# A change to a kernel

A Trainium2 kernel in raw Bass. Each change is traced through the code before it is run; then its result is given, and at the end why.

## The inputs

From the reference program:

~~~python
D_MODEL = 1024
BATCH = 1
SEQ = 256
DEPTH = 2
GRID_W = 64
CTX_LEN = 256
HEAD_DIM = 64
MIX_W = D_MODEL
Q_BLOCK = 128
ROPE_THETA = 10000.0
DIFF_HEADS = MIX_W // 2 // (2 * HEAD_DIM)
DIFF_QK = DIFF_HEADS * 2 * HEAD_DIM
DIFF_V = DIFF_HEADS * 2 * HEAD_DIM
GQA_HEADS = MIX_W // 2 // HEAD_DIM
GQA_KV_HEADS = max(1, GQA_HEADS // 4)
GQA_GROUP = GQA_HEADS // GQA_KV_HEADS
GQA_Q = GQA_HEADS * HEAD_DIM
GQA_KV_W = GQA_KV_HEADS * HEAD_DIM
AB_Q = DIFF_QK + GQA_Q
AB_KV = DIFF_QK + DIFF_V + 2 * GQA_KV_W
AB_OUT = DIFF_V + GQA_Q
WINDOW = 128
WIN_HEADS = MIX_W // 2 // HEAD_DIM
WIN_KV_HEADS = max(1, WIN_HEADS // 4)
WIN_GROUP = WIN_HEADS // WIN_KV_HEADS
WIN_Q = WIN_HEADS * HEAD_DIM
WIN_KV_W = WIN_KV_HEADS * HEAD_DIM
NA_HEADS = MIX_W // 2 // HEAD_DIM
NA_W = NA_HEADS * HEAD_DIM
NA_ROWS_MAX = 8
NA_COLS = 16
CD_Q = WIN_Q + NA_W
CD_KV = 2 * WIN_KV_W + 2 * NA_W
CD_OUT = WIN_Q + NA_W
N_GROUPS = 4
EXPERTS_PER_GROUP = 8
TOP_K_IN_GROUP = 2
MOE_BLOCK = 128
def setup_inputs(seed=0):
    out = dict(first_inputs(seed))
    for name, value in second_inputs(seed + 1).items():
        if name != "x":
            out[name + "_2"] = value
    return out
def setup_inputs(seed=0):
    import zlib
    import numpy as np
    out = dict(_drawn_inputs(seed))
    spreads = {}
    factors = {'mod_b': 5.454,
     'diff_lambda': 7.594,
     'diff_subln_g': 52.28,
     'gqa_qk_g': 63.425,
     'cd_w_out': 4.265,
     'win_sink': 40.815,
     'na_rpb': 51.881,
     'moe_b_group': 64.0,
     'moe_b_router': 54.472,
     'attn_sinks_2': 8.0}
    for name, (base, spread) in spreads.items():
        noise = np.random.default_rng([zlib.crc32(name.encode()), seed]).standard_normal(out[name].shape)
        drawn = base * np.exp(spread * noise) if base else spread * noise
        out[name] = jnp.asarray(drawn.astype(out[name].dtype))
    for name, factor in factors.items():
        out[name] = (out[name] * factor).astype(out[name].dtype)
    return out
~~~

## The kernel

This version passes the check below. Parts that the changes do not touch are left out, as marked.

~~~python
from contextlib import ExitStack
import numpy as np
import concourse.bass as bass
from concourse import mybir
ALU = mybir.AluOpType
ACT = mybir.ActivationFunctionType
AX = mybir.AxisListType
F32 = mybir.dt.float32
I32 = mybir.dt.int32
U32 = mybir.dt.uint32
P = 128
D = 1024
KC = D // P
TS = 256
HD = 64
DEPTH = 2
NE = 32
CAP = 64
FH = 512
RING = 6
NBLK = 48
FFN = 2816
FC = FFN // P
ALPHA = (2.0 * DEPTH) ** 0.25
SCALE = HD ** -0.5
NEG = -1e30
LAM_INIT = 0.2
CONSTS = {}
def build_consts():
    parts, at = [], 0
    def add(name, a):
        nonlocal at
        a = np.asarray(a, np.float32).reshape(P, -1)
        CONSTS[name] = (at, a.shape[1])
        parts.append(a)
        at += a.shape[1]
    p = np.arange(P)
    add("ident", np.eye(P))
    add("ones", np.ones((P, P)))
    add("mean_d", np.full((P, P), 1.0 / D))
    add("minus_mean_d", np.full((P, P), -1.0 / D))
    add("mean_p", np.full((P, P), 1.0 / P))
    add("mean_h", (p[:, None] // HD == p[None, :] // HD) / HD)
    add("before", p[:, None] < p[None, :])
    other = np.where(p % HD < HD // 2, p + HD // 2, p - HD // 2)
    add("swap", p[:, None] == other[None, :])
    t = np.arange(TS)
    inv = 10000.0 ** (-np.arange(HD // 4, dtype=np.float32) / np.float32(HD // 4))
    inv = inv.astype(np.float32)
    ang = np.concatenate([(t // 64).astype(np.float32)[:, None] * inv, (t % 64).astype(np.float32)[:, None] * inv], -1)
    cos, sin = np.cos(ang).T, np.sin(ang).T
    add("cos", np.tile(cos, (4, 1)))
    add("sin", np.concatenate([-sin, sin, -sin, sin], 0))
    q = (np.arange(2)[None, :] * P + p[:, None])[:, :, None]
    k = np.arange(TS)[None, None, :]
    col0 = np.clip(q % 64 - 8, 0, 48)
    add("iota", np.tile(np.arange(CAP), (P, 1)))
    add("pick_side", (p[:, None] % 32 == np.arange(2)[None, :]))
    add("place", np.tile(np.arange(34), (P, 1)))
    add("place_after", np.tile(np.arange(-1, 34), (P, 1)))
    add("falling", np.tile([4, 3, 2, 1], (P, 1)))
    add("filled", np.tile(np.arange(8) * CAP, (P, 1)))
    add("expert", p[:, None])
    add("both_halves", (p[:, None] % 64 == np.arange(36)[None, :]))
    add("eps_ln", np.full((P, 1), 1e-5))
    add("eps_rms", np.full((P, 1), 1e-6))
    add("near", np.where(np.abs(q - k) <= 128, 0.0, NEG))
    add("nbhd", np.where((k % 64 >= col0) & (k % 64 < col0 + 16), 0.0, NEG))
    add("swa", np.where((q - k >= 0) & (q - k < 128), k - q, NEG))
    add("causal", np.where(q - k >= 0, k - q, NEG))
    return np.ascontiguousarray(np.concatenate(parts, 1))
CONST_ARRAY = build_consts()
def program(nc, A, out):
    stack = ExitStack()
    with stack:
        def sb(name, shape, dt=F32):
            return stack.enter_context(nc.sbuf_tensor(name, shape, dt))
        sems = {}
        def sem(name):
            if name not in sems:
                sems[name] = stack.enter_context(nc.semaphore(name))
            return sems[name]
        def dram(name, shape, dt=F32):
            return nc.dram_tensor(name, shape, dt, kind="Internal").ap()
        NT = NE + 2
        ring = sb("ring", [P, RING, 4096])
        h = sb("h", [P, 2, KC, TS])
        a = sb("a", [P, 2, KC, TS])
        W = sb("W", [P, 15872])
        cst = sb("cst", [P, CONST_ARRAY.shape[1]])
        mods = sb("mods", [P, DEPTH, 6 * KC, 2])
        modb = sb("modb", [P, DEPTH, 6 * KC])
        lng = sb("lng", [P, 4, KC])
        lnb = sb("lnb", [P, 4, KC])
        lng2 = sb("lng2", [P, 4, KC])
        lnb2 = sb("lnb2", [P, 4, KC])
# ... lines 97 to 111 left out
        PS = stack.enter_context(nc.psum_tensor("PS", [P, 8, 512], F32))
        Xd = dram("slot_in_dram", [(NBLK + 13) * CAP, D])
        Yd = dram("slot_out_dram", [(NBLK + 10) * CAP, D])
        Bd = dram("rpb_dram", [7, 8, 64, 64])
        def C(name):
            o, n = CONSTS[name]
            return cst[:, o:o + n]
        def CR(name, n):
            return C(name).rearrange("p (t k) -> p t k", t=n)
        ident = C("ident")
        def carve(at, *shape):
            n = int(np.prod(shape))
            v = W[:, at:at + n]
            names = "abcd"[:len(shape)]
            if len(shape) > 1:
                v = v.rearrange(f"p ({' '.join(names)}) -> p {' '.join(names)}",
                                **{names[i]: shape[i] for i in range(len(shape) - 1)})
            return v
        tiles = []
        def cols(name, w, n0, n=512):
            tiles.append((name, lambda r, n=n: r[:, 0:KC * n].rearrange("p (c n) -> p c n", c=KC),
                          w[:, n0:n0 + n].rearrange("(c p) n -> p c n", p=P)))
        def rows(name, w, k0, k=512):
            c = k // P
            tiles.append((name, lambda r, c=c: r[:, 0:c * D].rearrange("p (c n) -> p c n", c=c),
                          w[k0:k0 + k, :].rearrange("(c p) n -> p c n", p=P)))
        EARLY = 6
# ... lines 139 to 176 left out
        SEG = [0, seg_start[0], seg_start[1], len(tiles)]
        def slot_of(seq):
            g = 0 if seq < SEG[1] else 1 if seq < SEG[2] else 2
            k = seq - SEG[g]
            return g, seq % RING, seq // RING + 1, k
        def loaded(slot):
            return sem(f"tile_loaded_{slot}")
        def moe_loaded(l, s, which):
            return sem(f"expert_{which}_loaded_{l}_{s}")
        def expert_bufs(l, s):
            r0 = SEG[l + 1] % RING
            if s < 2:
                three = [ring[:, (r0 + 3 * s + k) % RING, :] for k in range(3)]
            else:
                three = [a[:, :, :, :].rearrange("p s c t -> p (s c t)"), W[:, 7680:11776], W[:, 0:4096]]
            return [t.rearrange("p (c n) -> p c n", c=4 if k == 2 else KC) for k, t in enumerate(three)]
        def place(base, p):
            return slice(base + p, base + p + 1) if isinstance(p, int) else bass.ds(p + base, 1)
        used = {}
        def engine_loop(eng, start, end):
            return nc.Fori(start, end, engines=[eng.engine], hint_back_edge=True)
        class Chain:
            def __init__(self, eng, name):
                self.eng, self.sem, self.n = eng, sem(name), 0
            def __call__(self, ins):
                self.n += 1
                ins.then_inc(self.sem, 1)
                self.eng.wait_ge(self.sem, self.n)
            def mark(self, ins):
                self.n += 1
                ins.then_inc(self.sem, 1)
                return self.n
            def wait(self, n):
                self.eng.wait_ge(self.sem, n)
        stage_count = {}
        def end_stage(eng, name):
            stage_count[name] = stage_count.get(name, 0) + 1
            eng.drain().then_inc(sem("stage_ended"), 1)
            eng.wait_ge(sem("stage_ended"), 4 * stage_count[name])
# ... lines 216 to 218 left out
        def row_bank(l, j):
            return PS[:, 7 if l else 3 if j >= 4 else 2 + j % 2, 0:P]
        def mods_bank(l, j):
            return PS[:, 6 if j >= EARLY else 7, 0:P] if l else PS[:, 3, 0:P] if j >= 4 else PS[:, 4 + j % 2, 0:P]
# ... lines 223 to 227 left out
        V = carve(9216, 4, 512)
        VS = carve(11264, 4, P)
        TMP = 11776
# ... lines 231 to 236 left out
        def proj_list(l):
            L = []
            def feat(tile, m, dst, n, rms=None, rope=False):
                L.append(dict(tile=tile, kind="f", m=m, dst=dst, n=n, rms=rms, rope=rope))
            def toks(tile, c0, n, dst, nt=4):
                for t in range(nt):
                    L.append(dict(tile=tile, kind="t", c0=c0, n=n, tt=t, dst=dst[:, t, 0:n], rms=None, rope=False))
# ... lines 244 to 264 left out
        PROJ = [proj_list(0), proj_list(1)]
        BANKS = dict(proj0=3, proj1=4)
# ... lines 267 to 284 left out
        def front_list():
            L = []
            def feat(tile, dst, count=4):
                for m in range(count):
                    L.append(dict(tile=tile, kind="f", c0=m * P, dst=dst[:, m, :]))
            def toks(tile, c0, n, dst):
                for t in range(2):
                    L.append(dict(tile=tile, kind="t", c0=c0, n=n, tt=t, dst=dst[:, t, :]))
# ... lines 293 to 304 left out
        FRONT = front_list()
        LEAD = 7
        SLOTS = len(FRONT) - LEAD
        S_PS, T_PS, V_PS, D_PS = (0, 1), (2, 3), (4, 5), (6, 7)
        Sm2 = carve(11776, 2, 2, TS)
        PT2 = carve(12800, 2, 512)
        def pairs_of(l):
            U = []
# ... lines 313 to 330 left out
        PAIRS = [pairs_of(l) for l in range(DEPTH)]
        NP_ = len(PAIRS[0])
# ... lines 333 to 336 left out
        ATT = TMP
        Pm = carve(ATT, 2, 2, 512)
        PT = carve(ATT + 2048, 2, 2, 512)
# ... lines 340 to 343 left out
        def halves(k):
            return slice(HD * k, HD * k + HD)
        def pair_units(stage):
            U = []
            def add(q, k, n, v, out, diff=False, mask=None, sinks=None, raw=None):
                U.append(dict(q=[q[halves(i)] for i in range(2)], k=[k[halves(i)] for i in range(2)], n=n, v=v, out=out,
                              diff=diff, mask=mask, sinks=sinks, raw=raw))
# ... lines 351 to 375 left out
        UNITS = {s: pair_units(s) for s in ("att0", "att1")}
        NDIFF = 16
        mod_rows_at = {i: j for j, i in enumerate((1, 4, 7, 10, 13, 16))}
        subln_at = {23 + m: m for m in range(4)}
        def quad(base, v):
            return small[:, base + 2 * (v % 4):base + 2 * (v % 4) + 2]
        def hv(T, c, buf=None):
            b = h if buf is None else buf
            return b[:, :, c, :] if T == 512 else b[:, 0, c, :]
        X = dict(xrow=carve(0, 4, D), xr=carve(4096, 512), xT=carve(4608, KC, CAP), hid=carve(5632, 512),
                 sil=carve(6144, 512), hidT=carve(6656, 4, CAP), ysb=carve(6912, 512), LT=carve(6912, 512),
                 y1=carve(0, 4, D), y2=carve(7680, 4, D))
        wgr = carve(12800, KC, CAP)
        rb = 13312
        R = {}
# ... lines 391 to 397 left out
        NI, BI, EI = 0, 34, 69
        def proj_total(L):
            nr, np_ = sum(e["rms"] is not None for e in L), sum(e["rope"] for e in L)
            return dict(mm=len(L), evacuated=len(L), squared=nr, stat=nr, root=nr, normed=nr, rotated=np_, roped=np_)
        def att_total(s):
            u = len(UNITS[s])
            return dict(scores=u, max=u, exp=u, probs=u, transposed=u, turned=u, pv=u, out=u)
        TAIL = dict(mm=0, gated=0, z=KC, squared=KC, summed=0, squares=0, stats=2, roots=3, var=1,
                    near=4, centred=4, scaled=KC, normed=KC)
        LN = dict(mm=KC, gated=0, z=KC, squared=KC, summed=KC - 1, squares=KC - 2, stats=2, roots=2, var=1,
                  near=2, centred=KC - 2, scaled=KC, normed=KC)
        FAMILIES = {
# ... lines 410 to 421 left out
        def sig(tag, what):
            return sem(f"{family[tag]}_{what}")
        def at(tag, what, v):
            base = 0
            for t, totals in FAMILIES[family[tag]]:
                if t == tag:
                    return sig(tag, what), base + v
                base += totals[what]
        LN_ORDER = {s: (6, 7, 0, 1, 2, 3, 4, 5) if s[0] == "d" else tuple(range(KC)) for s in
                    ("mix0", "mix1", "mix2_0", "mix2_1", "down_0", "down_1")}
        LN_T = {s: 512 if s == "mix0" else TS for s in LN_ORDER}
        def ln_bufs(tag):
            T, b = LN_T[tag], 6656 if tag in ("mix0", "mix1") else 11776
            return {k: carve(b + i * T, T) for i, k in enumerate(("sum6", "sum7", "sq6", "msq", "std"))}
        def ln_square(tag, p):
            return carve(14848 + (p % 2) * 512, LN_T[tag])
        def tail_bufs(s):
            return {k: carve(4096 + 768 * s + 256 * i, TS) for i, k in enumerate(("msq", "std", "minus_mean"))}
        def tail_square(c):
            return carve(14848 + 256 * c if c < 4 else 11776 + 256 * (c - 4), TS)
        def tail_bank(s, c):
            return PS[:, 4 * s + c // 2, c % 2 * TS:c % 2 * TS + TS]
# ... lines 444 to 450 left out
        def wide(ap, T):
            return ap.rearrange("p (s t) -> p s t", s=2) if T == 512 else ap
        @block.tensor
        def _(pe):
            taken, held = [0], []
            def take(name):
                seq = taken[0]
                assert tiles[seq][0] == name, (tiles[seq][0], name)
                held.append(seq)
                g, slot, n, _ = slot_of(seq)
                pe.wait_ge(loaded(slot), 16 * n)
                taken[0] += 1
                return tiles[seq][1](ring[:, slot, :])
            def release(s, v, newest=False):
                used[held.pop(-1 if newest else 0)] = (s, v)
# ... lines 466 to 481 left out
            def modulation_turn(l, j):
                pe.wait_ge(sem("mod_row_copied"), 12 * l + j + 1)
                if l == 0 and 2 <= j < 4:
                    pe.wait_ge(sem("mod_taken"), j - 1)
                if l and j >= EARLY:
                    pe.wait_ge(sem("mod_taken"), 12 * l + j)
                pe.transpose(mods_bank(l, j), (late_row if l and j >= EARLY else mrow)[:, j % 2, :], ident)\
                  .then_inc(sem("mods_mm"), 1)
# ... lines 490 to 495 left out
            def project(tag, L, tile_name, x, wide):
# ... lines 497 to 499 left out
                def stats(g):
                    nonlocal n_rms
                    if g >= 0 and L[g]["rms"] is not None:
                        pe.wait_ge(*at(tag, "squared", n_rms + 1))
                        if n_rms >= 2:
                            pe.wait_ge(*at(tag, "root", n_rms - 1))
                        pe.matmul(PS[:, 4 + n_rms % 2, 0:512], C("mean_h"), sq_b[:, n_rms % 2, :],
                                  start=True, stop=True).then_inc(sig(tag, "stat"), 1)
                        n_rms += 1
                def rotate(g):
                    nonlocal n_rope
                    if g >= 0 and L[g]["rope"]:
                        pe.wait_ge(*at(tag, "evacuated", g + 1))
                        if L[g]["rms"] is not None:
                            pe.wait_ge(*at(tag, "normed", sum(x["rms"] is not None for x in L[:g + 1])))
                        if n_rope >= 2:
                            pe.wait_ge(*at(tag, "roped", n_rope - 1))
                        pe.matmul(PS[:, 6 + n_rope % 2, 0:TS], C("swap"), L[g]["dst"][:, 0:TS],
                                  start=True, stop=True).then_inc(sig(tag, "rotated"), 1)
                        n_rope += 1
                for g, e in enumerate(L):
# ... lines 521 to 524 left out
                    for c in range(KC):
# ... lines 526 to 529 left out
                        if e["kind"] == "f":
                            T = e["n"]
# ... lines 532 to 578 left out
            def attention(stage):
                U = UNITS[stage]
# ... lines 581 to 633 left out
            def out_proj(tag, tile_name, T, x):
                for g in range(KC):
                    if g % 4 == 0:
                        w = take(tile_name)
                    if g >= 6:
                        pe.wait_ge(*at(tag, "z", g - 5))
                    for c in range(KC):
                        mm = pe.matmul(PS[:, g % 6, 0:T], w[:, c, (g % 4) * P:(g % 4) * P + P], x[:, c, 0:T],
                                       start=(c == 0), stop=(c == KC - 1))
                    mm.then_inc(sig(tag, "mm"), 1)
                    if g % 4 == 3:
                        release(*at(tag, "mm", g + 1))
# ... lines 646 to 723 left out
            def tail_turn(l, tt):
                pe.wait_ge(sem("mixed"), 4 * l + tt + 1)
                for c in range(KC):
                    mm = pe.transpose(tail_bank(tt // 2, c)[:, tt % 2 * P:tt % 2 * P + P], X["y1"][:, tt, c * P:c * P + P], ident)
                    if c % 2:
                        mm.then_inc(sem("moe_back"), 1)
# ... lines 730 to 743 left out
            def tail_centre(tag, s):
                pe.wait_ge(*at(tag, "roots", 2))
                for c in range(4, KC):
                    pe.matmul(tail_bank(s, c), ident, h[:, s, c, :], start=True, stop=False)
                    pe.matmul(tail_bank(s, c), ident, tail_bufs(s)["minus_mean"], start=False, stop=True)\
                      .then_inc(sig(tag, "centred"), 1)
            def moe(l):
                T = 512 if l == 0 else TS
# ... lines 752 to 763 left out
                def turn_rows(k):
                    hf, tt = divmod(k, nt)
                    if k >= 3:
                        pe.wait_ge(sem("rows_copied"), r1 + k - 2)
                    for c in range(4):
                        mm = pe.transpose(PS[:, 4 + k % 3, c * P:c * P + P],
                                          a[:, tt // 2, 4 * hf + c, (tt % 2) * P:(tt % 2) * P + P], ident)
                    mm.then_inc(sem("rows_turned"), 1)
# ... lines 772 to 812 left out
                def turn_block():
                    for c in range(4):
                        mm = pe.transpose(PS[:, 0, c * P:c * P + P], X["xr"][:, c * P:c * P + P], ident)
                    mm.then_inc(sem(f"x_turned{l}"), 1)
# ... lines 817 to 820 left out
                def one_expert(s, at, use):
                    w1, w3, w2 = expert_bufs(l, s)
                    n = pe.value_load(tab_i[0:1, place(NI, at)], min_val=1, max_val=8)
                    b0 = pe.value_load(tab_i[0:1, place(BI + 1, at)], min_val=0, max_val=NBLK + 1)
                    ins_at, outs_at = (32 * use, 16 * use) if isinstance(use, int) else (pe.snap(use * 32), pe.snap(use * 16))
                    pe.wait_ge(moe_loaded(l, s, "in"), ins_at)
                    pe.sem_inc(sem("engine_step"), 1)
                    with engine_loop(pe, 0, n) as k:
# ... lines 829 to 833 left out
                        for hf in range(2):
                            n0 = 256 * hf
                            for c in range(KC):
                                x = X["xT"][:, 2 * (c % 4) + c // 4, :]
                                pe.matmul(PS[0:CAP, 2 + hf, 0:256], x, w1[:, c, n0:n0 + 256], start=(c == 0),
                                          stop=(c == KC - 1), skip_group_check=True)
                                mm = pe.matmul(PS[CAP:P, 2 + hf, 0:256], x, w3[:, c, n0:n0 + 256], start=(c == 0),
                                               stop=(c == KC - 1), skip_group_check=True)
                            mm.then_inc(sem(f"w13_half{l}" if hf == 0 else f"w13_done{l}"), 1)
                        def turn_hidden(hf):
                            pe.wait_ge(sem(f"hidden{l}"), halves_done[hf])
                            pe.sem_inc(sem("engine_step"), 1)
                            for c in (2 * hf, 2 * hf + 1):
                                t = pe.transpose(PS[:, 4 + hf, c * CAP:c * CAP + CAP], X["hid"][0:CAP, c * P:c * P + P],
                                                 ident[0:CAP, 0:CAP])
                            t.then_inc(sem(f"hidden_turned{l}"), 1)
                        turn_hidden(0)
# ... lines 851 to 858 left out
                        for hf in range(2):
                            pe.wait_ge(sem(f"hidden_ready{l}"), halves_done[hf])
                            pe.sem_inc(sem("engine_step"), 1)
                            for c in (2 * hf, 2 * hf + 1):
                                for h2 in range(2):
                                    mm = pe.matmul(PS[h2 * CAP:h2 * CAP + CAP, 6, :], X["hidT"][:, c, :],
                                                   w2[:, c, h2 * 512:h2 * 512 + 512], start=(c == 0), stop=(c == 3),
                                                   skip_group_check=True)
# ... lines 867 to 962 left out
        def _(act):
# ... lines 964 to 990 left out
                def bias_in(t, r):
                    for kr in range(4):
                        act.dma_start(rpbT[64 * r:64 * r + 64, t, :, 64 * kr:64 * kr + 64],
                                      Bd[kr - (2 * t + r) + 3].rearrange("h q k -> q h k")).then_inc(sem("rpb_loaded"), 16)
# ... lines 995 to 1001 left out
                def root(g):
                    nonlocal n_rms
                    if g >= 0 and L[g]["rms"] is not None:
                        act.wait_ge(*at(tag, "stat", n_rms + 1))
                        if n_rms >= 2:
                            act.wait_ge(*at(tag, "normed", n_rms - 1))
                        act.activation(rs_b[:, n_rms % 2, :], PS[:, 4 + n_rms % 2, :], ACT.Sqrt, bias=C("eps_rms"))\
                           .then_inc(sig(tag, "root"), 1)
                        n_rms += 1
# ... lines 1011 to 1039 left out
            def attention(stage):
                U = UNITS[stage]
# ... lines 1042 to 1082 left out
                def evacuate(g):
                    e = FRONT[g]
                    act.wait_ge(*at(tag, "mm", g + 1))
                    n = TS if e["kind"] == "f" else e["n"]
                    act.activation(e["dst"], PS[:, D_PS[g % 2], 0:n], ACT.Copy).then_inc(sig(tag, "evacuated"), 1)
# ... lines 1088 to 1132 left out
                        act.wait_ge(*at(tag, "z", g - 1))
                    for s in range(T // TS):
                        ins = act.activation(carve(13824 + (g % 2) * 512 + s * TS, TS), PS[:, g % 6, s * TS:s * TS + TS],
                                             ACT.Copy, scale=mods[:, l, 2 * KC + g, s:s + 1])
                    ins.then_inc(sig(tag, "gated"), 1)
                    if g:
                        ln_squared(tag, g - 1)
            def ln_squared(tag, p):
                T = LN_T[tag]
                act.wait_ge(*at(tag, "z", p + 1))
                if p >= 2:
                    act.wait_ge(*at(tag, "squares", max(1, p - 2)))
                act.activation(wide(ln_square(tag, p), T), hv(T, LN_ORDER[tag][p]), ACT.Square)\
                   .then_inc(sig(tag, "squared"), 1)
            def layernorm(tag, gain, bias):
                T, B = LN_T[tag], ln_bufs(tag)
                if tag not in ("mix0", "mix1"):
                    act.activation(small[:, 49:50], C("eps_ln"), ACT.Sqrt)
                for p in range(KC - 1 if tag in ("mix0", "mix1") else 0, KC):
                    ln_squared(tag, p)
                act.wait_ge(*at(tag, "stats", 1))
                act.activation(B["msq"], PS[:, 6, 0:T], ACT.Square).then_inc(sig(tag, "roots"), 1)
                act.wait_ge(*at(tag, "var", 1))
                act.activation(B["std"], B["msq"], ACT.Sqrt, bias=C("eps_ln")).then_inc(sig(tag, "roots"), 1)
                for c in range(KC):
                    act.wait_ge(*at(tag, "scaled", c + 1))
                    act.activation(hv(T, c), hv(T, c), ACT.Identity, scale=gain[:, c:c + 1], bias=bias[:, c:c + 1])\
                       .then_inc(sig(tag, "normed"), 1)
            def tail_weight(l, tt):
                act.wait_ge(sem(f"y_gathered_{tt}"), 32 * (l + 1))
                act.activation(X["y1"][:, tt, :], X["y1"][:, tt, :], ACT.Copy, scale=w12[:, 0, tt:tt + 1])\
                   .then_inc(sem("weighted"), 1)
            def tail_squares(tag, s, chunks):
                for c in chunks:
                    act.wait_ge(*at(tag, "z", c + 1))
                    act.activation(tail_square(c), h[:, s, c, :], ACT.Square).then_inc(sig(tag, "squared"), 1)
            def tail_norm(tag, l, s):
                B = tail_bufs(s)
                act.wait_ge(*at(tag, "stats", 1))
                act.activation(B["msq"], tail_bank(s, 0), ACT.Square).then_inc(sig(tag, "roots"), 1)
                act.activation(B["minus_mean"], tail_bank(s, 0), ACT.Copy, scale=-1.0).then_inc(sig(tag, "roots"), 1)
                act.wait_ge(*at(tag, "var", 1))
                act.activation(B["std"], B["msq"], ACT.Sqrt, bias=C("eps_ln")).then_inc(sig(tag, "roots"), 1)
                for c in range(KC):
                    act.wait_ge(*at(tag, "scaled", c + 1))
                    act.activation(h[:, s, c, :], h[:, s, c, :], ACT.Identity, scale=lng[:, 2 * l + 1, c:c + 1],
                                   bias=lnb[:, 2 * l + 1, c:c + 1]).then_inc(sig(tag, "normed"), 1)
            def moe(l):
                T = 512 if l == 0 else TS
                nt = T // P
                if l == 0:
                    act.wait_ge(sem("blocks_zeroed"), 16 * 13)
                act.wait_ge(sem("logit_rows"), 2 * l + 1)
                act.activation(X["LT"][:, 0:T], PS[:, 2, 0:T], ACT.Copy).then_inc(sem("logit_rows_copied"), 1)
                r1 = 0 if l == 0 else 8
                for k in range(2 * nt):
                    hf, tt = divmod(k, nt)
                    act.wait_ge(sem("rows_turned"), r1 + k + 1)
                    act.activation(X["xrow"][:, tt, hf * 512:hf * 512 + 512], PS[:, 4 + k % 3, :], ACT.Copy)\
                       .then_inc(sem("rows_copied"), 1)
                act.wait_ge(sem("group_max"), l + 1)
                act.activation(R["ge"][:, 0:nt, :], R["ge"][:, 0:nt, :], ACT.Exp).then_inc(sem("group_exp"), 1)
                act.wait_ge(sem("pair_diff"), l + 1)
                act.activation(R["f"][:, 2, 0:nt], R["f"][:, 2, 0:nt], ACT.Exp).then_inc(sem("pair_exp"), 1)
                act.wait_ge(sem("routed"), l + 1)
                def rows_in(row):
                    for q in range(2):
                        act.dma_start(X["xr"][q * CAP:q * CAP + CAP, :], Xd[row, q * 512:q * 512 + 512])\
                           .then_inc(sem(f"xr_landed{l}"), 16)
                def block_in():
                    act.activation(X["xT"], PS[:, 0, :].rearrange("p (c t) -> p c t", c=KC), ACT.Copy)\
                       .then_inc(sem(f"x_ready{l}"), 1)
                act.wait_ge(sem("x_scattered"), 128 if l == 0 else 192)
                rows_in(slice(0, CAP))
                act.wait_ge(sem("outs_zeroed"), 16 * (NBLK * CAP // 256))
                act.wait_ge(sem(f"x_turned{l}"), 1)
                block_in()
                rows_in(slice(CAP, 2 * CAP))
                triples = act.value_load(np_i[0:1, 0:1], min_val=2, max_val=11)
                def one_expert(s, at, use):
                    act.activation(small[:, 48:49], C("eps_ln"), ACT.Silu)
                    n = act.value_load(tab_i[0:1, place(NI, at)], min_val=1, max_val=8)
                    b0 = act.value_load(tab_i[0:1, place(BI + 1, at)], min_val=0, max_val=NBLK + 1)
                    with engine_loop(act, 0, n) as k:
                        j1 = act.snap(b0 + k + 1)
                        j2 = act.snap(b0 + k + 2)
                        stored = act.snap((b0 + k + 1) * 32)
                        for hf in range(2):
                            n0 = 256 * hf
                            act.wait_ge(sem(f"w13_done{l}" if hf else f"w13_half{l}"), j2 if hf else j1)
                            act.sem_inc(sem("engine_step"), 1)
                            act.activation(X["sil"][CAP:P, n0:n0 + 256], PS[0:CAP, 2 + hf, 0:256], ACT.Silu)\
                               .then_inc(sem(f"silu{l}"), 1)
                        act.wait_ge(sem(f"x_turned{l}"), j2)
                        act.sem_inc(sem("engine_step"), 1)
                        block_in()
                        rows_in(bass.ds(b0 * CAP + k * CAP + 2 * CAP, CAP))
                        act.wait_ge(sem(f"y_stored{l}"), stored)
                        act.sem_inc(sem("engine_step"), 1)
                        act.wait_ge(sem(f"w2_done{l}"), j2)
                        act.sem_inc(sem("engine_step"), 1)
                        act.activation(X["ysb"], PS[:, 6, :], ACT.Copy).then_inc(sem(f"y_copied{l}"), 1)
                        act.wait_ge(sem(f"y_copied{l}"), j2)
                        act.sem_inc(sem("engine_step"), 1)
                        for h2 in range(2):
                            act.dma_start(Yd[bass.ds(b0 * CAP + k * CAP, CAP), h2 * 512:h2 * 512 + 512],
                                          X["ysb"][h2 * CAP:h2 * CAP + CAP, :]).then_inc(sem(f"y_stored{l}"), 16)
                if l:
                    for s in range(2):
                        one_expert(s, s, 1)
                with engine_loop(act, 0, triples) as i:
                    for q in range(3):
                        if l:
                            one_expert((q + 2) % 3, i * 3 + (q + 2), i + (2 if q else 1))
                        else:
                            one_expert(q, i * 3 + q, i + 1)
                final = act.value_load(tab_i[0:1, bass.ds(triples * 3 + BI + 2 * l, 1)], min_val=0, max_val=NBLK + 1)
                extent = act.value_load(tab_i[0:1, bass.ds(triples * 3 - 1 + 2 * l, 1)], min_val=1, max_val=8)
                act.wait_ge(sem(f"y_stored{l}"), act.snap((final + extent + 1) * 32))
                act.sem_inc(sem("engine_step"), 1)
                act.sem_inc(sem("y_all"), 1)
                act.wait_ge(sem(f"xr_landed{l}"), act.snap((final + extent + 2) * 32))
                act.sem_inc(sem("engine_step"), 1)
                end_stage(act, "act")
                act.activation(small[:, 49:50], C("eps_ln"), ACT.Sqrt)
                tail_weight(l, 0)
                tail_weight(l, 1)
                tail_squares(f"moe{l}_0", 0, range(0, 4))
                if l == 0:
                    tail_weight(l, 2)
                tail_squares(f"moe{l}_0", 0, range(4, KC))
                if l == 0:
                    tail_weight(l, 3)
                tail_norm(f"moe{l}_0", l, 0)
            project("proj0", PROJ[0], (kraw, kT[:, 4:6, :], 512))
            attention("att0")
            gated("mix0", 0, 512)
            layernorm("mix0", lng[:, 0, :], lnb[:, 0, :])
            moe(0)
            project("proj1", PROJ[1], (kraw, kT[:, 4:6, :], 512), rpb=True)
            attention("att1")
            gated("mix1", 1, TS)
            layernorm("mix1", lng[:, 2, :], lnb[:, 2, :])
            moe(1)
            for l in range(DEPTH):
                front(l)
                tag = f"branch_{l}"
                act.wait_ge(*at(f"front_{l}", "evacuated", len(FRONT)))
                for b in range(3):
# ... lines 1282 to 1295 left out
        def _(dve):
# ... lines 1297 to 1300 left out
            def take_mod_tile(l, j):
                dve.wait_ge(sem("mods_mm"), 12 * l + j + 1)
                part = mods_bank(l, j).rearrange("p (j r) -> p j r", r=32)[:, :, 0:2]
                bias = modb[:, l, 4 * j:4 * j + 4].unsqueeze(2).to_broadcast([P, 4, 2])
                o = mods[:, l, 4 * j:4 * j + 4, :]
                if j // 2 in (1, 4):
                    ins = dve.scalar_tensor_tensor(out=o, in0=part, scalar=1.0, in1=bias, op0=ALU.add, op1=ALU.add)
                else:
                    ins = dve.tensor_tensor(o, part, bias, ALU.add)
                ins.then_inc(sem("mod_taken"), 1)
            def copy_mod_row(l, j):
                dve.wait_ge(sem("mod_rows"), 12 * l + j + 1)
                if j >= 2:
                    dve.wait_ge(sem("mods_mm"), 12 * l + j - 1)
                dve.tensor_copy((late_row if l and j >= EARLY else mrow)[:, j % 2, :], row_bank(l, j)).then_inc(sem("mod_row_copied"), 1)
# ... lines 1316 to 1321 left out
            def modulate(l, shift, T, tag=None):
                for c in range(KC):
                    if tag:
                        dve.wait_ge(*at(tag, "normed", c + 1))
                    for s in range(T // TS):
                        ins = dve.tensor_scalar(a[:, s, c, :], h[:, s, c, :], mods[:, l, (shift + 1) * KC + c, s:s + 1],
                                                mods[:, l, shift * KC + c, s:s + 1], ALU.mult, ALU.add)
                    if shift == 3:
                        ins.then_inc(sem("a_ready"), 1)
                    else:
                        ins.then_inc(sem("first_a_ready"), 1)
# ... lines 1333 to 1404 left out
            def attention(stage):
                U = UNITS[stage]
# ... lines 1407 to 1463 left out
                def finish(v):
                    u, b = U[v], 2 * (v % 2)
                    dve.wait_ge(*at(tag, "exp", v + 1))
                    total, inverse = small[:, 16 + b:18 + b], small[:, 32 + b:34 + b]
                    if u["sink"]:
                        link(dve.tensor_tensor(total, total, small[:, 24 + b:26 + b], ALU.add))
                    link(dve.reciprocal(inverse, total))
                    for i in range(2):
                        p = Sm2[:, v % 2, i, 0:u["n"]]
                        ins = dve.tensor_scalar(p, p, inverse[:, i:i + 1], None, ALU.mult)
                    ins.then_inc(sig(tag, "probs"), 1)
# ... lines 1475 to 1510 left out
            def residual(tag, T, gated):
                if gated:
                    dve.memset(wgr[:, :, 36:CAP], 0.0).then_inc(sem("router_cleared"), 1)
                B = ln_bufs(tag)
                for p, g in enumerate(LN_ORDER[tag]):
# ... lines 1516 to 1537 left out
            def layernorm(tag):
                T, B = LN_T[tag], ln_bufs(tag)
                def near(c):
                    dve.tensor_tensor(hv(T, c), hv(T, c), wide(PS[:, 6, 0:T], T), ALU.subtract).then_inc(sig(tag, "near"), 1)
# ... lines 1542 to 1556 left out
            def tail_mix(l, tt):
                dve.wait_ge(sem("weighted"), 4 * l + tt + 1)
                dve.scalar_tensor_tensor(out=X["y1"][:, tt, :], in0=X["y2"][:, tt, :], scalar=w12[:, 1, tt:tt + 1],
                                         in1=X["y1"][:, tt, :], op0=ALU.mult, op1=ALU.add).then_inc(sem("mixed"), 1)
            def tail_residual(tag, l, s):
                for c in range(KC):
                    dve.wait_ge(sem("moe_back"), 16 * l + 4 * (2 * s + 1) + c // 2 + 1)
                    dve.scalar_tensor_tensor(out=h[:, s, c, :], in0=tail_bank(s, c), scalar=mods[:, l, 5 * KC + c, s:s + 1],
                                             in1=h[:, s, c, :], op0=ALU.mult, op1=ALU.add).then_inc(sig(tag, "z"), 1)
            def tail_norm(tag, l, s):
                B = tail_bufs(s)
                def near(c):
                    dve.tensor_tensor(h[:, s, c, :], h[:, s, c, :], B["minus_mean"], ALU.add).then_inc(sig(tag, "near"), 1)
                def next_input(c):
                    dve.wait_ge(*at(tag, "normed", c + 1))
                    dve.tensor_scalar(a[:, s, c, :], h[:, s, c, :], mods[:, 1, KC + c, s:s + 1], mods[:, 1, c, s:s + 1],
                                      ALU.mult, ALU.add).then_inc(sem("next_a_ready"), 1)
# ... lines 1574 to 1596 left out
            def moe(l):
                T = 512 if l == 0 else TS
# ... lines 1599 to 1605 left out
                G = L[:, :, 0:4]
# ... lines 1607 to 1651 left out
                dve.tensor_scalar(key, ident[0:NE, 0:NE], rank, None, ALU.mult).then_inc(sem("block_counts"), 1)
                link(dve.tensor_scalar(R["nbB"][0:NE, :], C("ones")[0:NE, :], hn[:, 8:9], float(CAP), ALU.mult, ALU.mult))
                link(dve.tensor_tensor(R["eh"][0:NE, :], C("expert")[0:NE, :], hn[:, 0:1], ALU.mult))
                dve.wait_ge(sem("orders"), 4 * l + 1)
# ... lines 1656 to 1675 left out
                SL = PS[:, 1, 0:NE * nt].rearrange("p (t e) -> p t e", e=NE)
# ... lines 1677 to 1715 left out
                def one_expert(s, at, use):
                    n = dve.value_load(tab_i[0:1, place(NI, at)], min_val=1, max_val=8)
                    b0 = dve.value_load(tab_i[0:1, place(BI + 1, at)], min_val=0, max_val=NBLK + 1)
                    with engine_loop(dve, 0, n) as k:
                        halves_done = [dve.snap((b0 + k) * 2 + 1), dve.snap((b0 + k) * 2 + 2)]
                        for hf in range(2):
                            n0 = 256 * hf
                            dve.wait_ge(sem(f"silu{l}"), halves_done[hf])
                            dve.sem_inc(sem("engine_step"), 1)
                            dve.tensor_tensor(X["hid"][0:CAP, n0:n0 + 256], X["sil"][CAP:P, n0:n0 + 256],
                                              PS[CAP:P, 2 + hf, 0:256], ALU.mult).then_inc(sem(f"hidden{l}"), 1)
                            dve.wait_ge(sem(f"hidden_turned{l}"), halves_done[hf])
                            dve.sem_inc(sem("engine_step"), 1)
                            dve.tensor_copy(X["hidT"][:, 2 * hf:2 * hf + 2, :],
                                            PS[:, 4 + hf, 2 * hf * CAP:2 * hf * CAP + 2 * CAP].rearrange("p (c t) -> p c t", c=2))\
                               .then_inc(sem(f"hidden_ready{l}"), 1)
                if l:
# ... lines 1733 to 1756 left out
            modulate(0, 3, 512, "mix0")
            moe(0)
            project("proj1", PROJ[1])
            dve.wait_ge(sem("consts_loaded"), 32)
            dve.wait_ge(sem("rpb_loaded"), 16 * 16)
            for hn in range(8):
                dve.scalar_tensor_tensor(out=rpbT[:, :, hn, :], in0=rpbT[:, :, hn, :], scalar=1.0 / SCALE,
                                         in1=CR("nbhd", 2), op0=ALU.mult, op1=ALU.add)
            end_stage(dve, "dve")
            attention("att1")
            residual("mix1", TS, True)
            layernorm("mix1")
            modulate(1, 3, TS, "mix1")
            moe(1)
            for l in range(DEPTH):
                front(l)
                tag = f"branch_{l}"
                for b in range(3):
                    dve.wait_ge(*at(tag, "gates", b + 1))
                    for m in range(KC):
                        dve.wait_ge(*at(tag, "mm", b * KC + m + 1))
                        if b == 0:
                            dve.tensor_tensor(M2[:, m, :], G2[b][:, m, :], PS[:, m, 0:TS], ALU.mult)\
                               .then_inc(sig(tag, "merged"), 1)
                        else:
                            link(dve.tensor_tensor(mt2[:, m % 2, :], G2[b][:, m, :], PS[:, m, 0:TS], ALU.mult))
                            dve.tensor_tensor(M2[:, m, :], M2[:, m, :], mt2[:, m % 2, :], ALU.add)\
                               .then_inc(sig(tag, "merged"), 1)
                residual(f"mix2_{l}", TS, False)
                layernorm(f"mix2_{l}")
                tag = f"ffn_{l}"
                for k in range(FC):
                    j, m = divmod(k, 4)
                    nm = min(4, FC - 4 * j)
                    dve.wait_ge(*at(tag, "silu", k + 1))
                    dve.wait_ge(*at(tag, "mm", 8 * j + nm + m + 1))
                    dve.tensor_tensor(hid2[:, k, :], sg2[:, m, :], PS[:, 4 + m, 0:TS], ALU.mult).then_inc(sig(tag, "hid"), 1)
                residual(f"down_{l}", TS, False)
                layernorm(f"down_{l}")
        @block.gpsimd
        def _(pool):
            link = Chain(pool, "pool_link")
            def idle(n):
                for _ in range(n):
                    end_stage(pool, "pool")
            def moe(l):
                T = 512 if l == 0 else TS
                nt = T // P
                pool.sem_inc(sem(f"y_stored{l}"), 32)
                pool.sem_inc(sem(f"y_copied{l}"), 1)
                pool.sem_inc(sem(f"w13_done{l}"), 1)
                pool.sem_inc(sem(f"w2_done{l}"), 1)
                pool.wait_ge(sem("dest"), l + 1)
                pool.wait_ge(sem("rows_copied"), 8 if l == 0 else 12)
                for tt in range(nt):
                    for k in range(2):
                        pool.indirect_dma_start(out=Xd[0:NBLK * CAP, :],
                                                out_offset=bass.IndirectOffsetOnAxis(ap=dest_i[:, k, tt:tt + 1], axis=0),
                                                in_=X["xrow"][:, tt, :], in_offset=None).then_inc(sem("x_scattered"), 16)
                end_stage(pool, "pool")
                pool.wait_ge(sem("y_all"), l + 1)
                for tt in range(nt):
                    for k, y in enumerate((X["y1"], X["y2"])):
                        pool.indirect_dma_start(out=y[:, tt, :], out_offset=None, in_=Yd[0:NBLK * CAP, :],
                                                in_offset=bass.IndirectOffsetOnAxis(ap=dest_i[:, k, tt:tt + 1], axis=0))\
                            .then_inc(sem(f"y_gathered_{tt}"), 16)
            idle(1)
            zeros = carve(5760, TS)
            pool.memset(zeros, 0.0).then_inc(sem("zero_rows"), 1)
            pool.wait_ge(sem("zero_rows"), 1)
            wide_zeros = zeros.unsqueeze(1).to_broadcast([P, 8, TS])
            for b in range(13):
                pool.dma_start(Xd[b * 256:b * 256 + 256, :].rearrange("(p r) (k n) -> p (r k) n", p=P, n=TS), wide_zeros)\
                    .then_inc(sem("blocks_zeroed"), 16)
            for b in range(NBLK * CAP // 256):
                pool.dma_start(Yd[b * 256:b * 256 + 256, :].rearrange("(p r) (k n) -> p (r k) n", p=P, n=TS), wide_zeros)\
                    .then_inc(sem("outs_zeroed"), 16)
            idle(1)
            pool.wait_ge(sem("blocks_zeroed"), 16 * 13)
            moe(0)
            for c in range(KC):
                pool.wait_ge(*at("moe0_0", "normed", c + 1))
                pool.tensor_scalar(guess_in[:, c, :], h[:, 0, c, :], mods[:, 1, 4 * KC + c, 0:1], mods[:, 1, 3 * KC + c, 0:1],
                                   ALU.mult, ALU.add).then_inc(sem("guess_in"), 1)
            idle(2)
            moe(1)
        @block.sync
        def _(sp):
            def load(seq):
                g, slot, n, k = slot_of(seq)
                name, view, src = tiles[seq]
                sp.dma_start(view(ring[:, slot, :]), src).then_inc(loaded(slot), 16)
            def expert(l, s, e):
                for k, w in enumerate(("moe_w1", "moe_w3", "moe_w2")):
                    c = 4 if k == 2 else KC
                    if isinstance(e, int):
                        src = A[w][l, e].rearrange("(c p) n -> p c n", c=c)
                    else:
                        src = A[w][l, bass.ds(e, 1)].rearrange("a (c p) n -> p (a c) n", c=c)
                    yield k, expert_bufs(l, s)[k], src, moe_loaded(l, s, "out" if k == 2 else "in")
            sp.wait_ge(sem("c_loaded"), 16)
            for g in range(3):
                for seq in range(SEG[g], SEG[g + 1]):
                    k = seq - SEG[g]
                    if g == 0 and k >= RING:
                        sp.wait_ge(*used[seq - RING])
                    elif g > 0 and k < RING:
                        l = g - 1
                        if k % 3 == 0:
                            last = sp.value_load(tab_i[0:1, bass.ds(triples * 3 + BI - 1 + 3 * l + k // 3, 1)],
                                                 min_val=0, max_val=NBLK + 1)
                            done = sp.snap(last + 1)
                        what = "w2_done" if k % 3 == 2 else "w13_done"
                        sp.wait_ge(sem(f"{what}{l}"), done)
                        if k == 1:
                            sp.wait_ge(sem(f"y_gathered_{1 if l else 3}"), 32 * (l + 1))
                    elif g > 0:
                        sp.wait_ge(*used[seq - RING])
                    load(seq)
                if g < 2:
                    l = g
                    sp.wait_ge(*((sem("guessed"), 1) if l else (sem("routed"), 1)))
                    for s in range(2):
                        first = guess_i[0:1, s:s + 1] if l else tab_i[0:1, EI + s:EI + s + 1]
                        e = sp.value_load(first, min_val=0, max_val=NE - 1)
                        for k, dst, src, landed in expert(l, s, e):
                            sp.wait_ge(*used[SEG[g + 1] - RING + 3 * s + k])
                            if l == 0 and s == 0 and k == 2:
                                sp.wait_ge(sem("xr_landed0"), 32)
                            sp.dma_start(dst, src).then_inc(landed, 16)
                    sp.wait_ge(sem("routed"), l + 1)
                    triples = sp.value_load(np_i[0:1, 0:1], min_val=2, max_val=11)
                    e = sp.value_load(tab_i[0:1, EI + 2:EI + 3], min_val=0, max_val=NE - 1)
                    sp.wait_ge(sem(f"xr_landed{l}"), 32)
                    for k, dst, src, landed in expert(l, 2, e):
                        sp.dma_start(dst, src).then_inc(landed, 16)
                    def next_expert(s, at):
                        e = sp.value_load(tab_i[0:1, place(EI, at)], min_val=0, max_val=NE - 1)
                        ahead = sp.value_load(tab_i[0:1, place(BI - 1, at)], min_val=0, max_val=NBLK + 1)
                        done = sp.snap(ahead + 1)
                        for k, dst, src, landed in expert(l, s, e):
                            what = "w2_done" if k == 2 else "w13_done"
                            sp.wait_ge(sem(f"{what}{l}"), done)
                            sp.dma_start(dst, src).then_inc(landed, 16)
                    if l:
                        next_expert(0, 3)
                        next_expert(1, 4)
                    with engine_loop(sp, 1, triples) as i:
                        for q in range(3):
                            next_expert((q + 2 * l) % 3, i * 3 + (q + 2 * l))
def kernel(**inputs):
    import concourse.bacc as _bacc
    from concourse.bass_utils import run_bass_kernel_spmd as _run
    def get(n):
        return np.asarray(inputs[n])
    def chunks(v):
        v = v.reshape(v.shape[:-1] + (-1, P))
        return np.moveaxis(v, -1, 0)
# ... lines 1915 to 1938 left out
    for name, v in arrays.items():
        v = np.ascontiguousarray(v)
        maps[f"in_{name}"] = v
        aps[name] = nc.dram_tensor(f"in_{name}", v.shape, mybir.dt.from_np(v.dtype), kind="ExternalInput").ap()
    out = nc.dram_tensor("out_dram", (P, KC, TS), F32, kind="ExternalOutput").ap()
# ... lines 1944 to 1947 left out
~~~

## The check

Each version is built for the chip and then run in the instruction-level simulator with its race detector on. The run must end, and the outputs must be finite and agree with the reference within bounds. A version can fail by a data race, a semaphore race, a deadlock, NaN or inf, wrong values, a read of memory that it has not written, or a refusal by the build. The simulator fills memory that was never written with NaN and refuses most reads of bytes that still belong to an earlier tile. The race detector takes semaphore waits and drains, with what follows from them, as order. Queue order serves between TensorE's matmuls and transposes, except in the row-tile case below; on another engine it does not order a compute instruction's write after an earlier compute instruction's read, whatever the distance. It also counts as data races, when nothing orders them, two engines on one PSUM bank and 32-partition quadrant, reads included; two matmuls from different row tiles of one tiling mode into one bank and quadrant; and two Pool instructions in which different Q7 cores both read or both write the same 16 partitions, the cores being counted from each operand's start partition. A wait on an engine's compute instruction covers its earlier compute instructions. Most reads of SBUF or PSUM bytes last written under another tensor's name are refused, padding included.

## Change 1, to the kernel above

~~~diff
--- before.py
+++ after.py
@@ -19,6 +19,7 @@
 FH = 512
 RING = 6
 NBLK = 48
+SURE = 16
 FFN = 2816
 FC = FFN // P
 ALPHA = (2.0 * DEPTH) ** 0.25
@@ -1204,7 +1205,7 @@
                        .then_inc(sem(f"x_ready{l}"), 1)
                 act.wait_ge(sem("x_scattered"), 128 if l == 0 else 192)
                 rows_in(slice(0, CAP))
-                act.wait_ge(sem("outs_zeroed"), 16 * (NBLK * CAP // 256))
+                act.wait_ge(sem("outs_zeroed"), 16 * ((NBLK - SURE) * CAP // 256))
                 act.wait_ge(sem(f"x_turned{l}"), 1)
                 block_in()
                 rows_in(slice(CAP, 2 * CAP))
@@ -1828,7 +1829,7 @@
             for b in range(13):
                 pool.dma_start(Xd[b * 256:b * 256 + 256, :].rearrange("(p r) (k n) -> p (r k) n", p=P, n=TS), wide_zeros)\
                     .then_inc(sem("blocks_zeroed"), 16)
-            for b in range(NBLK * CAP // 256):
+            for b in range(SURE * CAP // 256, NBLK * CAP // 256):
                 pool.dma_start(Yd[b * 256:b * 256 + 256, :].rearrange("(p r) (k n) -> p (r k) n", p=P, n=TS), wide_zeros)\
                     .then_inc(sem("outs_zeroed"), 16)
             idle(1)
~~~

### Trace

1. The diff, hunk by hunk.
   - Hunk 1 adds the Python constant `SURE = 16`. It touches no buffer.
   - Hunk 2 changes the ScalarE threshold on `outs_zeroed` from `16 * (NBLK * CAP // 256)` to `16 * ((NBLK - SURE) * CAP // 256)`.
   - Hunk 3 starts the Pool zeroing loop over DRAM `Yd` at `SURE * CAP // 256` instead of 0. Source is `zeros`, semaphore is `outs_zeroed`.

2. Name check for hunk 1. The printed names include `NBLK`, `CAP`, `RING`, `S_PS`, `SL` and `SEG`; none collides with `SURE`. Closed.

3. Semaphore count. Before, 48*64//256 = 12 DMAs gave 192, and the wait was 16*12 = 192. After, the loop is `range(4, 12)`, so 8 DMAs give 128. The wait is 16*(32*64//256) = 16*8 = 128, since `*` and `//` associate from the left. The Trainium skill says that a SWDGE DMA posts all 16 increments and that only the full count means landed. The wait equals the full total of all eight, so no subset can meet it. No other printed line waits on `outs_zeroed`; the left-out parts of `moe` cannot be checked for one.

4. Rows zeroed. First trip b=4 covers 1024:1280, middle trip b=8 covers 2048:2304, last b=11 covers 2816:3072. Rows 0:1024, that is blocks 0 to 15, lose their zeros. Each DMA keeps its shape.

5. Does anything read rows 0:1024 before they are written? The printed reader is Pool's gather, `in_=Yd[0:NBLK * CAP, :]` with `dest_i` offsets. Even if the whole 3072-row operand counts as read, the question is whether blocks 0 to 15 are written in layer 0.

6. Writers: `act.dma_start(Yd[bass.ds(b0 * CAP + k * CAP, CAP), h2 * 512:h2 * 512 + 512], ...)`. Two halves cover all 1024 columns of 64 rows. `b0` comes from `tab_i` at `BI + 1 + at`. Block k of an expert writes block b0+k, and the semaphore values confirm one running numbering: `w13_done` starts at 1 from Pool, and block b0+k waits for `j2` = b0+k+2. Block 0 waits for 2, block 15 for 17. A gap in numbering would leave those waits unmet, so blocks run contiguously from 0.

7. How many blocks at least? In layer 0 `T = 512`, `nt = 4`, and the scatter issues 4*2 DMAs (`x_scattered` 128 = 8*16), each of 128 rows: 1024 assignments, two for each of 512 tokens. A block holds `CAP` = 64 slots, so distinct slots need at least 1024/64 = 16 blocks. Uneven experts only add blocks: each rounding up adds less than one, so 32 experts stay below 16+32 = 48. The dest and table arithmetic is partly left out, but `filled` (0, 64, …, 448) and the `nbB` product with `CAP` agree with whole blocks of 64. Padding entries have `min_val=1` and write further blocks. Thus blocks 0 to 15 are always among those stored, and `SURE` is exactly the lower bound.

8. Could a stored block carry unwritten data? `X["ysb"]` is copied from all of `PS[:, 6, :]`, both 64-partition halves filled by the `h2` matmuls. The `Xd` zeroing still covers 13*256 = 3328 rows, 52 blocks, so partial blocks have finite inputs. The hunk does not touch that loop.

9. Is every store landed before the gather? `act.wait_ge(sem(f"y_stored{l}"), act.snap((final + extent + 1) * 32))` covers Pool's initial 32 plus 32 per block. With 16 blocks that is 17*32 = 544, the full total. Then `y_all` is incremented and Pool waits `sem("y_all"), l + 1`. Ordered.

10. Layer 1 has `T = 256`, 512 assignments, and may write as few as 8 blocks. Does it leave rows 512:1024 unwritten? No: `Yd` is the same tensor, and layer 0 wrote blocks 0 to 15. Its own rows are stored before its gather.

11. Can zeroing still collide with a store? Blocks 16 to 47 are zeroed by the eight DMAs; ScalarE waits for 128 before its first `block_in()` and any store. Blocks 0 to 15 have one writer less, so no write-after-write pair is new.

12. Lifetime of `zeros`: W 5760:6016, inside `hid` at 5632:6144. The first `hid` write follows `silu`, after w1/w3 matmuls on `xT`, after `x_ready`, after the 128 wait. All eight reads of `zeros` are complete by then; `blocks_zeroed` covers the 13 others. Shortening the loop opens no reuse race.

13. Weighing: the riskiest access is the gather of `Yd[0:3072]` with blocks 0 to 15 no longer zeroed. The 1024 scattered assignments at 64 a block force at least 16 contiguous stores, and the `y_stored` wait orders them. The printed code shows no fault; a pass is the forecast, with the left-out routing and any hidden stale wait as the remaining doubt.

Verdict before the run: it passes the check (chance of passing: 91 in 100).

### Result

The version passed the check.

## Why change 1 passed

A near version deadlocked:

~~~text
DeadlockException: Deadlock detected!
simulate(): machine quiescent with 5 timeline(s) still parked — deadlock:
  The program has branches, so an instruction said to be still to come may never run.
  Core 0: ACT is stuck at I-7453 (EventSemaphore, just before kernel.py:1203): outs_zeroed (Sem231) is 0 and must be >= 192. Nothing found on this core adds to it.
  Core 0: PE is stuck at I-2000 (EventSemaphore, just before kernel.py:838): x_ready0 (Sem161) is 0 and must be >= 1. ACT I-7454 (Activation, kernel.py:1203) would add 1, but comes 1 instruction after I-7453, where ACT is stuck; 3 more instructions would add to it.
[cut]
~~~

From that version to this one:

~~~diff
--- before.py
+++ after.py
@@ -20,4 +20,5 @@
 RING = 6
 NBLK = 48
+SURE = 16
 FFN = 2816
 FC = FFN // P
@@ -1205,5 +1206,5 @@
                 act.wait_ge(sem("x_scattered"), 128 if l == 0 else 192)
                 rows_in(slice(0, CAP))
-                act.wait_ge(sem("outs_zeroed"), 16 * (NBLK * CAP // 256))
+                act.wait_ge(sem("outs_zeroed"), 16 * ((NBLK - SURE) * CAP // 256))
                 act.wait_ge(sem(f"x_turned{l}"), 1)
                 block_in()
@@ -1829,4 +1830,7 @@
                 pool.dma_start(Xd[b * 256:b * 256 + 256, :].rearrange("(p r) (k n) -> p (r k) n", p=P, n=TS), wide_zeros)\
                     .then_inc(sem("blocks_zeroed"), 16)
+            for b in range(SURE * CAP // 256, NBLK * CAP // 256):
+                pool.dma_start(Yd[b * 256:b * 256 + 256, :].rearrange("(p r) (k n) -> p (r k) n", p=P, n=TS), wide_zeros)\
+                    .then_inc(sem("outs_zeroed"), 16)
             idle(1)
             pool.wait_ge(sem("blocks_zeroed"), 16 * 13)
~~~

The gather names all of `Yd[0:NBLK * CAP, :]`, 3072 rows, while the zeroing now starts at row 1024. Those of rows 0 to 1023 that it gathers must therefore come from expert stores. Layer 0 scatters 4*2 DMAs of 128 rows, 1024 assignments; at `CAP` = 64 slots a block that is at least 16 blocks under any routing, exactly `SURE`. ScalarE waits for `act.snap((final + extent + 1) * 32)` on `y_stored` before raising `y_all`, on which the gather waits. In layer 1 the same tensor is already written.

The count agrees too: `range(4, 12)` issues 8 DMAs, 128 increments, and the wait asks 16*8 = 128. The Trainium skill gives 16 per DMA and says only the full count means landed.

The near version had no `Yd` zeroing loop, yet kept `16 * (NBLK * CAP // 256)`. Its message says `outs_zeroed` is 0, must reach 192, and nothing adds to it. ScalarE stops there, so the next `block_in()` never raises `x_ready0`, where TensorE is parked. The third hunk restores increments and the second matches the wait to them; the first supplies their common constant. The rule is in the code and the message: a wait needs increments that reach it.

On a chip. No chip run of this version is shown, and a pass in the simulator leaves that open.

The trace in hindsight. Step 7 decided it: 1024 assignments over 64 slots force 16 blocks, with step 3 matching 8*16 = 128 on both sides. Step 7 leans on routing lines partly left out, as it says, and step 6 infers contiguous block numbers from the waits. Step 12 relies on a TensorE wait on `x_ready` that is not printed; the near run's message shows that wait for `x_ready0`. The pass settles, for the simulator, the doubt about a stale `outs_zeroed` wait and about unwritten rows under the wide gather. Other routings were not run; the lower bound covers them by arithmetic.

To carry over. When an initialising loop is shortened, recount its semaphore total against the wait, and show for all inputs that other ordered writes cover those of the dropped rows that are read, before the read.
